# A change to a kernel

A Trainium2 kernel in raw Bass. Each change is traced through the code before it is run; then its result is given, and at the end why.

## The inputs

From the reference program:

~~~python
D_MODEL = 1024
BATCH = 1
SEQ = 256
DEPTH = 2
HEAD_DIM = 64
MOBA_HEADS = 8
SWA_HEADS = 8
SWA_KV_HEADS = 2
MOBA_WIDTH = MOBA_HEADS * HEAD_DIM
SWA_WIDTH = SWA_HEADS * HEAD_DIM
SWA_KV_WIDTH = SWA_KV_HEADS * HEAD_DIM
MIX_WIDTH = MOBA_WIDTH + SWA_WIDTH
IN_WIDTH = 3 * MOBA_WIDTH + SWA_WIDTH + 2 * SWA_KV_WIDTH
MOBA_BLOCK = 256
MOBA_TOPK = 3
MOBA_Q_CHUNK = 32
SWA_WINDOW = 128
D_FF = -(-8 * D_MODEL // (3 * 256)) * 256
ROPE_THETA = 10000.0
EPS = 1e-6
NEG_INF = -1e30
SPLIT_OFFSETS = [MOBA_WIDTH, 2 * MOBA_WIDTH, 3 * MOBA_WIDTH,
                 3 * MOBA_WIDTH + SWA_WIDTH, 3 * MOBA_WIDTH + SWA_WIDTH + SWA_KV_WIDTH]
kernel_name = "hymba_moba_swa_sink_sandwich_trunk"
_drawn_inputs = setup_inputs
def setup_inputs(seed: int = 0) -> dict:
    key = jax.random.key(seed)
    ks = jax.random.split(key, 16)
    f32 = jnp.float32
    def nrm(k, shape, scale):
        return jax.random.normal(k, shape, f32) * scale
    def gain(k, width):
        return 1.0 + 0.05 * jax.random.normal(k, (DEPTH, width), f32)
    return {
        "x": jax.random.normal(ks[0], (BATCH, SEQ, D_MODEL), f32),
        "w_in": nrm(ks[1], (DEPTH, D_MODEL, IN_WIDTH), D_MODEL ** -0.5),
        "b_in": nrm(ks[2], (DEPTH, IN_WIDTH), 0.02),
        "w_out": nrm(ks[3], (DEPTH, MIX_WIDTH, D_MODEL), MIX_WIDTH ** -0.5),
        "g_attn_pre": gain(ks[4], D_MODEL),
        "g_attn_post": gain(ks[5], D_MODEL),
        "g_moba_out": gain(ks[6], MOBA_WIDTH),
        "g_swa_out": gain(ks[7], SWA_WIDTH),
        "attn_sinks": nrm(ks[8], (DEPTH, SWA_HEADS), 0.5),
        "g_ffn_pre": gain(ks[9], D_MODEL),
        "g_ffn_post": gain(ks[10], D_MODEL),
        "w_gate": nrm(ks[11], (DEPTH, D_MODEL, D_FF), D_MODEL ** -0.5),
        "w_up": nrm(ks[12], (DEPTH, D_MODEL, D_FF), D_MODEL ** -0.5),
        "w_down": nrm(ks[13], (DEPTH, D_FF, D_MODEL), D_FF ** -0.5),
    }
def setup_inputs(seed=0):
    import zlib
    import numpy as np
    out = dict(_drawn_inputs(seed))
    spreads = {}
    factors = {'attn_sinks': 3.348}
    for name, (base, spread) in spreads.items():
        noise = np.random.default_rng([zlib.crc32(name.encode()), seed]).standard_normal(out[name].shape)
        drawn = base * np.exp(spread * noise) if base else spread * noise
        out[name] = __import__('jax').numpy.asarray(drawn.astype(out[name].dtype))
    for name, factor in factors.items():
        out[name] = (out[name] * factor).astype(out[name].dtype)
    return out
~~~

## The kernel

This version passes the check below. Parts that the changes do not touch are left out, as marked.

~~~python
from contextlib import ExitStack
import concourse.bass as bass
from concourse import mybir
F32 = mybir.dt.float32
F32R = mybir.dt.float32r
BF16 = mybir.dt.bfloat16
ACT = mybir.ActivationFunctionType
ALU = mybir.AluOpType
AX = mybir.AxisListType
P = 128
D = 1024
T = 2
SEQ = P * T
HEAD = 64
HEADS = 8
GROUP = HEADS * HEAD
KV = 2 * HEAD
IN = 4 * GROUP + 2 * KV
FF = 2816
BANK = 512
SCALE = HEAD ** -0.5
EPS = 1e-6
NEG = -1e30
MOBA, SWA = 0, 1
BLOCK = 2048
BLOCKS = [("in", 0, 8, 3 * GROUP + GROUP, 256)]
for col in (3 * GROUP, GROUP, 0, 2 * GROUP):
    BLOCKS += [("in", k, 4, col, BANK) for k in (0, 4)]
FIRST_OUT = len(BLOCKS)
BLOCKS += [("out", k, 4, col, BANK) for k in (4, 0) for col in (0, BANK)]
FIRST_FFN = len(BLOCKS)
FFN_CHUNKS = -(-FF // BANK)
# ... lines 33 to 35 left out
FIRST_DOWN = len(BLOCKS)
KF = FF // P
KF_OWN = 20
BLOCKS += [("down", k, 2, 0, D) for k in range(0, KF, 2)]
NB = len(BLOCKS)
PROJ_COLS = [(4 * GROUP, 256), (3 * GROUP, BANK), (GROUP, BANK), (0, BANK), (2 * GROUP, BANK)]
RAW = 3
SLOTS = 4
SKIP_AT = 38
def slot(b, slots=SLOTS):
    return b % slots if b < SKIP_AT else (b - NB) % slots
def before(b, slots=SLOTS):
    c = b - 1
    while slot(c % NB, slots) != slot(b, slots):
        c -= 1
    return c
def freed_by(b):
    needs = [max(before(x) for x in range(c + 1)) for c in range(NB)]
    return [c for c in range(NB) if needs[c] == b]
def completes(b, t):
    m, k0, nk, col, n = BLOCKS[b]
    if m == "down":
        return [("down", t, c) for c in range(2)] if k0 + nk == KF else []
    if m == "out":
        return [("out", t, col // BANK)] if k0 == 0 else []
    if k0 + nk < D // P:
        return []
    return [("proj", (b + 1) // 2, t)] if m == "in" else [(m, col // BANK, t)]
ROUNDS = [(0, (0, 1, 2, 3)), (1, (0, 1)), (1, (2, 3))]
class Order:
    def __init__(self, names):
        self.names = list(names)
        self.at = {n: i for i, n in enumerate(self.names)}
        self.n = len(self.names)
        self.said = 0
    def tick(self, name):
        assert self.names[self.said % self.n] == name, (self.names[self.said % self.n], name)
        self.said += 1
    def before(self, L, name):
        return L * self.n + self.at[name]
    def done(self, L, name):
        return L * self.n + self.at[name] + 1
HOLDS = [[] for _ in range(8)]
# ... lines 79 to 102 left out
HOLDS[7] += [("ft", c, 1) for c in range(FFN_CHUNKS)]
BANK_OF = {name: b for b in range(8) for name in HOLDS[b]}
def trunk(nc, x_in, w_in, b_in, w_out, g_attn_pre, g_attn_post, g_moba, g_swa, sinks_in,
          g_ffn_pre, g_ffn_post, w_gate, w_up, w_down, cos_in, sin_in, out):
    depth = w_in.shape[0]
    weights = {"in": w_in, "out": w_out, "gate": w_gate, "up": w_up, "down": w_down}
    with ExitStack() as ctx:
        def sb(name, shape, dt=F32):
            return ctx.enter_context(nc.sbuf_tensor(name, shape, dt))
        def sem(name):
            return ctx.enter_context(nc.semaphore(name))
        x = sb("x", [P, T, D])
        actT = {s: sb("actT_" + s, [P, D // P, SEQ], F32R) for s in "hl"}
        fT = {s: sb("fT_" + s, [P, KF_OWN, SEQ], F32R) for s in "hl"}
        raw = sb("raw", [P, RAW, BLOCK])
# ... lines 118 to 120 left out
        gain_a = sb("gain_a", [P, D])
        gain_b = sb("gain_b", [P, D])
        work = sb("work", [P, 11, BANK])
        stage = [work[:, t, :] for t in range(T)]
# ... lines 125 to 127 left out
        o = [work[:, 8 + t, :] for t in range(T)]
        rope_tmp = work[:, 10, :]
        y = [work[:, 0:2, :], work[:, 4:6, :]]
        silu = [work[:, 6 + t, :] for t in range(T)]
        f = [work[:, 8 + t, :] for t in range(T)]
        v = {MOBA: sb("v_moba", [P, T, GROUP]), SWA: sb("v_swa", [P, T, KV])}
        qT = {g: sb(f"qT_{g}", [P, 4, SEQ]) for g in (MOBA, SWA)}
# ... lines 135 to 137 left out
        masks = sb("masks", [P, 4, P], BF16)
# ... lines 139 to 151 left out
        junk = [[silu[t].bitcast(BF16) for t in range(T)], [rope_tmp.bitcast(BF16)] * T]
        bank = [ctx.enter_context(nc.psum_tensor(f"bank{b}", [P, BANK], F32)) for b in range(8)]
        x_in_done = [sem(f"x_in_done{t}") for t in range(T)]
        tables_in = sem("tables_in")
        bias_in = [sem(f"bias_in{n}") for n in range(2)]
        gain_ffn_in = sem("gain_ffn_in")
        sinks_loaded = sem("sinks_loaded")
        gain_a_in = sem("gain_a_in")
        gain_b_in = sem("gain_b_in")
        raw_in = [sem(f"raw_in{r}") for r in range(RAW)]
# ... lines 162 to 164 left out
        hi_ready = sem("hi_ready")
        lo_ready = sem("lo_ready")
        block_used = sem("block_used")
        full = [sem(f"full{b}") for b in range(8)]
        drained = [sem(f"drained{b}") for b in range(8)]
        hiT_ready = sem("hiT_ready")
        x_ready = sem("x_ready")
        rows_ready = sem("rows_ready")
# ... lines 173 to 187 left out
        HELD = [Order(names) for names in HOLDS]
        RAW_IN = [Order([b for b in range(NB) if slot(b, RAW) == n]) for n in range(RAW)]
        USED = Order([b for b in range(NB) if not completes(b, T - 1)])
        tiles = [(ph, t) for ph in range(2) for t in range(T)]
        X_READY, ROWS, SQ_X, R_X, R_Y = (Order(tiles) for _ in range(5))
        SQ_Y = Order([(ph, t, c) for ph, t in tiles for c in range(2)])
        groups = [(SWA, 0), (SWA, 1), (MOBA, 0), (MOBA, 1)]
        O_READY, R_O, O_SCALED = (Order(groups) for _ in range(3))
        ROTATED = Order([(0, 0), (1, 0), (0, 1), (1, 1), (2, 0), (2, 1), (3, 0), (3, 1)])
        rounds = [(g, r) for g in (SWA, MOBA) for r in range(3)]
        MAX = Order(rounds)
        PV = Order([(g, r, j) for g, r in rounds for j in range(2) if r == 1 or j == 0])
        SINK_ARG, SINK_EXP = Order([0, 1]), Order([0, 1])
        HIT = Order([("ht", 0, 0, 0), ("ht", 0, 0, 1), ("ht", 0, 1, 0), ("ht", 0, 1, 1), ("mix", SWA, 0),
                     ("mix", SWA, 1), ("mix", MOBA, 0), ("mix", MOBA, 1), ("ht", 1, 0, 0), ("ht", 1, 0, 1),
                     ("ht", 1, 1, 0), ("ht", 1, 1, 1)] + [("ft", c, t) for c in range(FFN_CHUNKS) for t in range(T)])
        def transposed(name):
            if name[0] == "ht":
                return actT, 4 * name[3], 4, name[2]
            if name[0] == "mix":
                return actT, 4 * name[1], 4, name[2]
            if 4 * name[1] < KF_OWN:
                return fT, 4 * name[1], 4, name[2]
            return actT, 4 * name[1] - KF_OWN, KF - 4 * name[1], name[2]
        def tokens(t):
            return slice(t * P, (t + 1) * P)
        def broadcast(row, width):
            return row.rearrange("(a n) -> a n", a=1).broadcast_to([P, width])
        block = ctx.enter_context(nc.Block())
        @block.sync
        def _(sp):
            def place_free(sem, count):
                sp.wait_ge(sem, count)
                sp.sem_inc(places_free, 1)
            def load_block(L, b, wait=True):
                m, k, nk, col, n = BLOCKS[b]
                r = slot(b, RAW)
                if wait:
                    place_free(lo_ready, L * NB + before(b, RAW) + 1)
                sp.dma_start(raw[:, r, :].rearrange("p (k n) -> p k n", k=nk),
                             weights[m][L, k * P:(k + nk) * P, col:col + n].rearrange("(k p) n -> p k n", p=P)
                             ).then_inc(raw_in[r], 16)
            def load_bias(L, ci):
                col, n = PROJ_COLS[ci]
                sp.dma_start(bias[:, ci % 2, 0:n], broadcast(b_in[L, col:col + n], n)).then_inc(bias_in[ci % 2], 16)
            def load_sinks(L):
                sp.dma_start(sinks[:].rearrange("p j i -> p (j i)"), broadcast(sinks_in[L], HEADS)
                             ).then_inc(sinks_loaded, 16)
            def projected(L, ci, t):
                name = ("proj", ci, t)
                place_free(drained[BANK_OF[name]], HELD[BANK_OF[name]].done(L, name) + 1)
            sp.dma_start(x[:, 0, :], x_in[0, 0:P, :]).then_inc(x_in_done[0], 16)
            sp.dma_start(gain_a[:], broadcast(g_attn_pre[0], D)).then_inc(gain_a_in, 16)
            load_block(0, 0, wait=False)
            load_block(0, 1, wait=False)
            load_block(0, 2, wait=False)
            load_bias(0, 0)
            sp.dma_start(x[:, 1, :], x_in[0, P:SEQ, :]).then_inc(x_in_done[1], 16)
            load_block(0, 3)
            sp.dma_start(cos[:], cos_in.rearrange("(t p) n -> p t n", p=P)).then_inc(tables_in, 16)
            sp.dma_start(sin[:], sin_in.rearrange("(t p) n -> p t n", p=P)).then_inc(tables_in, 16)
            load_sinks(0)
            load_bias(0, 1)
# ... lines 251 to 282 left out
            for t in range(T):
                sp.wait_ge(x_ready, X_READY.done(depth - 1, (1, t)))
                sp.dma_start(out[0, tokens(t), :], x[:, t, :]).then_inc(out_done, 16)
            sp.wait_ge(out_done, 16 * T)
        @block.gpsimd
        def _(pool):
            for b in range(8):
                pool.sem_inc(drained[b], 1)
            pool.sem_inc(block_used, USED.n)
            nc.gpsimd.memset(ident[:], 0.0).then_inc(const_ready, 1)
            nc.gpsimd.memset(ident16[:], 0.0).then_inc(const_ready, 1)
            nc.gpsimd.memset(masks[:], 0.0).then_inc(const_ready, 1)
            nc.gpsimd.memset(minus_half, -0.5).then_inc(const_ready, 1)
            nc.gpsimd.memset(eps, EPS).then_inc(const_ready, 1)
            pool.wait_ge(const_ready, 5)
            for m in (ident, ident16):
                nc.gpsimd.affine_select(out=m[:], in_=m[:], compare_op=ALU.not_equal, fill=1.0, base=0,
# ... lines 300 to 305 left out
            PER_LAYER = 20
            n_step = [0]
            def link(L, ins):
                n_step[0] += 1
                ins.then_inc(pool_step, 1)
                pool.wait_ge(pool_step, n_step[0])
            def rotate(L, ci, t):
# ... lines 313 to 327 left out
                if ci:
                    b = BANK_OF["qk", ci - 1, t]
                    pool.wait_ge(full[b], HELD[b].done(L, ("qk", ci - 1, t)))
                if (ci, t) != ROTATED.names[0]:
                    pool.wait_ge(rotated, ROTATED.before(L, (ci, t)))
                nc.gpsimd.tensor_tensor(dst[:, :, :, 0:half], x1, c, ALU.mult)
                nc.gpsimd.tensor_tensor(tmp[0], x2, s, ALU.mult)
# ... lines 335 to 337 left out
                nc.gpsimd.tensor_tensor(dst[:, :, :, half:HEAD], dst[:, :, :, half:HEAD], tmp[1], ALU.add
                                        ).then_inc(rotated, 1)
                ROTATED.tick((ci, t))
            def rms_x(L, ph, t):
                pool.wait_ge(squares_x, SQ_X.done(L, (ph, t)))
                nc.gpsimd.tensor_tensor(ss_x[:, t:t + 1], ss_x[:, t:t + 1], eps, ALU.add).then_inc(eps_added, 1)
                pool.wait_ge(eps_added, R_X.done(L, (ph, t)))
                nc.gpsimd.tensor_tensor(rstd_x[:, t:t + 1], ss_x[:, t:t + 1], minus_half, ALU.pow
                                        ).then_inc(rstd_x_ready, 1)
                R_X.tick((ph, t))
            def rms_y(L, ph, t):
                pool.wait_ge(squares_y, SQ_Y.done(L, (ph, t, 0)))
                link(L, nc.gpsimd.tensor_tensor(ss_y[:, t, 0:1], ss_y[:, t, 0:1], eps, ALU.add))
                pool.wait_ge(squares_y, SQ_Y.done(L, (ph, t, 1)))
                link(L, nc.gpsimd.tensor_tensor(ss_y[:, t, 0:1], ss_y[:, t, 0:1], ss_y[:, t, 1:2], ALU.add))
                nc.gpsimd.tensor_tensor(rstd_y[:, t:t + 1], ss_y[:, t, 0:1], minus_half, ALU.pow
                                        ).then_inc(rstd_y_ready, 1)
                R_Y.tick((ph, t))
            def rms_o(L, g, t):
                b = BANK_OF["pv", g, t]
                pool.wait_ge(drained[b], HELD[b].done(L, ("pv", g, t)) + 1)
                link(L, nc.gpsimd.tensor_tensor(ss_o[:, t:t + 1], ss_o[:, t:t + 1], eps, ALU.add))
                nc.gpsimd.tensor_tensor(rstd_o[:, t:t + 1], ss_o[:, t:t + 1], minus_half, ALU.pow
                                        ).then_inc(rstd_o_ready, 1)
                R_O.tick((g, t))
            pool.wait_ge(const_ready, 10)
            rms_x(0, 0, 0)
            pool.wait_ge(tables_in, 32)
            rms_x(0, 0, 1)
            for L in range(depth):
# ... lines 368 to 391 left out
        def _(act):
            def hi(L, b, wait=True):
                r = slot(b, RAW)
                act.wait_ge(raw_in[r], RAW_IN[r].done(L, b) * 16)
                last = before(b)
                if last < 0 and completes(last % NB, T - 1):
                    pass
                elif completes(last % NB, T - 1):
                    name = completes(last, T - 1)[-1]
                    act.wait_ge(full[BANK_OF[name]], HELD[BANK_OF[name]].done(L, name))
                elif wait:
                    act.wait_ge(block_used, USED.done(L, last % NB) + (USED.n if last >= 0 else 0))
                nc.scalar.activation(w["h"][:, slot(b), :], raw[:, r, :], ACT.Copy).then_inc(hi_ready, 1)
            def after(L, b):
                for c in freed_by(b):
                    hi(L, c)
            def hiT(L, name):
                b = BANK_OF[name]
                dst, k, nk, t = transposed(name)
                act.wait_ge(full[b], HELD[b].done(L, name))
                nc.scalar.activation(dst["h"][:, k:k + nk, tokens(t)],
                                     bank[b][:, 0:nk * P].rearrange("p (k n) -> p k n", k=nk), ACT.Copy
                                     ).then_inc(hiT_ready, 1)
                HIT.tick(name)
            def sum_x(L, ph, t):
                nc.scalar.activation(junk[ph][t], x[:, t, :], ACT.Square, scale=D ** -0.5,
                                     accum_out=ss_x[:, t:t + 1]).then_inc(squares_x, 1)
                SQ_X.tick((ph, t))
            def sum_y(L, ph, t, halves=(0, 1)):
                for c in halves:
                    name = ("down" if ph else "out", t, c)
                    b = BANK_OF[name]
                    act.wait_ge(full[b], HELD[b].done(L, name))
                    nc.scalar.activation(y[t][:, c, :], bank[b][:], ACT.Square, scale=D ** -0.5,
                                         accum_out=ss_y[:, t, c:c + 1]).then_inc(squares_y, 1)
                    SQ_Y.tick((ph, t, c))
            def keep_qk(L, ci, t):
                b = BANK_OF["qk", ci, t]
                act.wait_ge(full[b], HELD[b].done(L, ("qk", ci, t)))
                dst = (kT[SWA], qT[SWA], kT[MOBA], qT[MOBA])[ci]
                n = dst.shape[1]
                nc.scalar.activation(dst[:, :, tokens(t)], bank[b][:, 0:n * P].rearrange("p (i n) -> p i n", i=n),
                                     ACT.Copy).then_inc(drained[b], 1)
# ... lines 435 to 448 left out
            def keep_probsT(L, g, r):
                act.wait_ge(full[4], HELD[4].done(L, ("pt", g, r, 0)))
                if (g, r) != (SWA, 0):
                    pg, pr = rounds[rounds.index((g, r)) - 1]
                    act.wait_ge(probsT_used, PV.done(L, (pg, pr, 0)))
                nc.scalar.activation(probsT[:, 0, :], bank[4][:], ACT.Copy).then_inc(drained[4], 1)
            def sink_exps(L, t):
                act.wait_ge(sink_arg_ready, SINK_ARG.done(L, t))
                nc.scalar.activation(sink_exp[:], sink_exp[:], ACT.Exp).then_inc(sink_exp_ready, 1)
                SINK_EXP.tick(t)
            def sum_o(L, g, t):
                b = BANK_OF["pv", g, t]
                act.wait_ge(o_ready, O_READY.done(L, (g, t)))
                nc.scalar.activation(bank[b][:], o[t], ACT.Square, scale=GROUP ** -0.5, accum_out=ss_o[:, t:t + 1]
                                     ).then_inc(drained[b], 1)
            def silus(L, c, t):
                n = min(BANK, FF - c * BANK)
                b = BANK_OF["gate", c, t]
                act.wait_ge(full[b], HELD[b].done(L, ("gate", c, t)))
                if c == 0:
                    act.wait_ge(rstd_x_ready, R_X.done(L, (1, t)))
                else:
                    bu = BANK_OF["up", c - 1, t]
                    act.wait_ge(drained[bu], HELD[bu].done(L, ("up", c - 1, t)) + 1)
                nc.scalar.activation(silu[t][:, 0:n], bank[b][:, 0:n], ACT.Silu, scale=rstd_x[:, t:t + 1]
                                     ).then_inc(drained[b], 1)
            act.wait_ge(x_in_done[0], 16)
            sum_x(0, 0, 0)
            hiT(0, ("ht", 0, 0, 0))
            hi(0, 0, wait=False)
            hiT(0, ("ht", 0, 0, 1))
            hi(0, 1, wait=False)
            hi(0, 2, wait=False)
            act.wait_ge(x_in_done[1], 16)
            sum_x(0, 0, 1)
            hi(0, 3)
            for L in range(depth):
                hiT(L, ("ht", 0, 1, 0))
                hiT(L, ("ht", 0, 1, 1))
                keep_qk(L, 0, 0)
                keep_qk(L, 1, 0)
                after(L, 0)
# ... lines 491 to 576 left out
        def _(dve):
            PER_LAYER = 15
            n_step = [0]
            def link(L, ins):
                n_step[0] += 1
                ins.then_inc(dve_step, 1)
                dve.wait_ge(dve_step, n_step[0])
            def lo(L, b):
                dve.wait_ge(hi_ready, L * NB + b + 1)
                nc.vector.tensor_tensor(w["l"][:, slot(b), :], raw[:, slot(b, RAW), :],
                                        w["h"][:, slot(b), :].bitcast(F32), ALU.subtract).then_inc(lo_ready, 1)
            def after(L, b):
                for c in freed_by(b):
                    lo(L, c)
            def loT(L, name):
                b = BANK_OF[name]
                dst, k, nk, t = transposed(name)
                dve.wait_ge(hiT_ready, HIT.done(L, name))
                nc.vector.tensor_tensor(dst["l"][:, k:k + nk, tokens(t)],
                                        bank[b][:, 0:nk * P].rearrange("p (k n) -> p k n", k=nk),
                                        dst["h"][:, k:k + nk, tokens(t)].bitcast(F32), ALU.subtract
                                        ).then_inc(drained[b], 1)
            def scale_rows(L, ph, t):
                if ph == 0:
                    dve.wait_ge(gain_a_in, (L * 3 + 1) * 16)
                else:
                    dve.wait_ge(gain_ffn_in, (L + 1) * 16)
                gain = gain_ffn if ph else gain_a[:]
                nc.vector.tensor_tensor(y[t].rearrange("p a n -> p (a n)"), x[:, t, :], gain, ALU.mult
                                        ).then_inc(rows_ready, 1)
                ROWS.tick((ph, t))
            def project(L, ci, t):
                b = BANK_OF["proj", ci, t]
                n = PROJ_COLS[ci][1]
                if t == 0:
                    dve.wait_ge(bias_in[ci % 2], (L * (3 - ci % 2) + ci // 2 + 1) * 16)
                if ci == 0:
                    dve.wait_ge(rstd_x_ready, R_X.done(L, (0, t)))
                dve.wait_ge(full[b], HELD[b].done(L, ("proj", ci, t)))
                if 0 < ci < 4:
                    dve.wait_ge(rotated, ROTATED.done(L, (ci - 1, t)))
                dst = v[MOBA][:, t, :] if ci == 4 else stage[t][:, 0:n]
                if ci == 0:
                    n = KV
                    nc.vector.scalar_tensor_tensor(v[SWA][:, t, :], bank[b][:, KV:2 * KV], rstd_x[:, t:t + 1],
                                                   bias[:, 0, KV:2 * KV], ALU.mult, ALU.add)
                nc.vector.scalar_tensor_tensor(dst[:, 0:n], bank[b][:, 0:n], rstd_x[:, t:t + 1],
                                               bias[:, ci % 2, 0:n], ALU.mult, ALU.add).then_inc(drained[b], 1)
            def maxima(L, g, r):
                t, pairs = ROUNDS[r]
                n = len(pairs)
                i = slice(pairs[0], pairs[0] + n)
                for j in range(2):
                    dve.wait_ge(full[4 + j], HELD[4 + j].done(L, ("scores", g, r, j)))
                    ins = nc.vector.tensor_reduce(top[:, j, i], bank[4 + j][:].rearrange("p (i n) -> p i n", i=n),
                                                  AX.X, ALU.max)
                link(L, ins)
                if g == SWA:
                    if r == 0:
                        dve.wait_ge(sinks_loaded, (L + 1) * 16)
                    link(L, nc.vector.scalar_tensor_tensor(top[:, :, i], top[:, :, i], SCALE, sinks[:, :, i],
                                                           ALU.mult, ALU.max))
                    ins = nc.vector.tensor_scalar(neg_max[:, g, t, :, i], top[:, :, i], -1.0, None, ALU.mult)
                else:
                    ins = nc.vector.tensor_scalar(neg_max[:, g, t, :, i], top[:, :, i], -SCALE, None, ALU.mult)
                ins.then_inc(max_ready, 1)
                MAX.tick((g, r))
                if g == SWA and r != 1:
                    dve.wait_ge(max_ready, MAX.done(L, (g, r)))
                    nc.vector.tensor_tensor(sink_exp[:], sinks[:], neg_max[:, g, t, :, :], ALU.add
                                            ).then_inc(sink_arg_ready, 1)
                    SINK_ARG.tick(t)
            def keep_probsT(L, g, r):
                dve.wait_ge(full[5], HELD[5].done(L, ("pt", g, r, 1)))
                if (g, r) != (SWA, 0):
                    pg, pr = rounds[rounds.index((g, r)) - 1]
                    if pr != 1:
                        dve.wait_ge(full[7], HELD[7].done(L, ("pv", pg, ROUNDS[pr][0])))
                    else:
                        dve.wait_ge(probsT_used, PV.done(L, (pg, pr, 1)))
                nc.vector.tensor_copy(probsT[:, 1, :], bank[5][:]).then_inc(drained[5], 1)
# ... lines 658 to 669 left out
                O_READY.tick((g, t))
            def scale_o(L, g, t):
                if (g, t) == (SWA, 0):
                    dve.wait_ge(gain_a_in, (L * 3 + 3) * 16)
                dve.wait_ge(rstd_o_ready, R_O.done(L, (g, t)))
                nc.vector.scalar_tensor_tensor(o[t], o[t], rstd_o[:, t:t + 1], gain_a[:, g * GROUP:(g + 1) * GROUP],
                                               ALU.mult, ALU.mult).then_inc(o_scaled, 1)
                O_SCALED.tick((g, t))
            def scale_y(L, ph, t):
                for c in range(2):
                    name = ("down" if ph else "out", t, c)
                    b = BANK_OF[name]
                    if (t, c) == (0, 0):
                        dve.wait_ge(gain_b_in, (L * 2 + ph + 1) * 16)
                    dve.wait_ge(squares_y, SQ_Y.done(L, (ph, t, c)))
                    nc.vector.tensor_tensor(y[t][:, c, :], bank[b][:], gain_b[:, c * BANK:(c + 1) * BANK], ALU.mult
                                            ).then_inc(drained[b], 1)
            def update_x(L, ph, t):
                b = BANK_OF["down" if ph else "out", t, 1]
                dve.wait_ge(drained[b], HELD[b].done(L, ("down" if ph else "out", t, 1)) + 1)
                dve.wait_ge(rstd_y_ready, R_Y.done(L, (ph, t)))
                nc.vector.scalar_tensor_tensor(x[:, t, :], y[t].rearrange("p a n -> p (a n)"), rstd_y[:, t:t + 1],
                                               x[:, t, :], ALU.mult, ALU.add).then_inc(x_ready, 1)
                X_READY.tick((ph, t))
            def swiglu(L, c, t):
                n = min(BANK, FF - c * BANK)
                b = BANK_OF["up", c, t]
                dve.wait_ge(full[b], HELD[b].done(L, ("up", c, t)))
                bg = BANK_OF["gate", c, t]
                dve.wait_ge(drained[bg], HELD[bg].done(L, ("gate", c, t)) + 1)
                if c:
                    bt = BANK_OF["ft", c - 1, t]
                    dve.wait_ge(full[bt], HELD[bt].done(L, ("ft", c - 1, t)))
                nc.vector.scalar_tensor_tensor(f[t][:, 0:n], bank[b][:, 0:n], rstd_x[:, t:t + 1], silu[t][:, 0:n],
                                               ALU.mult, ALU.mult).then_inc(drained[b], 1)
            dve.wait_ge(x_in_done[0], 16)
            scale_rows(0, 0, 0)
            loT(0, ("ht", 0, 0, 0))
            lo(0, 0)
            loT(0, ("ht", 0, 0, 1))
            lo(0, 1)
            lo(0, 2)
            dve.wait_ge(x_in_done[1], 16)
            scale_rows(0, 0, 1)
            for L in range(depth):
                project(L, 0, 0)
                lo(L, 3)
                project(L, 1, 0)
                loT(L, ("ht", 0, 1, 0))
                loT(L, ("ht", 0, 1, 1))
                project(L, 0, 1)
                after(L, 0)
                after(L, 1)
                maxima(L, SWA, 0)
                project(L, 1, 1)
                after(L, 2)
                keep_probsT(L, SWA, 0)
                after(L, 3)
                project(L, 2, 0)
# ... lines 729 to 815 left out
        def _(pe):
            def claim(L, name):
                b = BANK_OF[name]
                HELD[b].tick(name)
                pe.wait_ge(drained[b], HELD[b].before(L, name) + 1)
                return bank[b]
            def landed(L, name):
                b = BANK_OF[name]
                pe.wait_ge(drained[b], HELD[b].done(L, name) + 1)
            def multiply(L, t, b, halves=(0, 1)):
                m, k0, nk, col, n = BLOCKS[b]
                first = k0 == (4 if m == "out" else 0)
                final = completes(b, t)
                if m == "in":
                    names = [("proj", (b + 1) // 2, t)]
                elif m == "down":
                    names = [("down", t, c) for c in range(2)]
                elif m == "out":
                    names = [("out", t, col // BANK)]
                else:
                    names = [(m, col // BANK, t)]
                if halves[0] == 0:
                    if t == 0:
                        pe.wait_ge(lo_ready, L * NB + b + 1)
                    if first:
                        for name in names:
                            claim(L, name)
                left, at = (fT, k0) if m == "down" else (actT, k0)
                if m == "down" and k0 >= KF_OWN:
                    left, at = actT, k0 - KF_OWN
                n = min(n, BANK)
                right = {s: w[s][:, slot(b), :].rearrange("p (k n) -> p k n", k=nk) for s in "hl"}
                steps = [(k, s, r, name) for k in range(halves[0] * nk // 2, (halves[-1] + 1) * nk // 2)
                         for s, r in (("h", "h"), ("h", "l"), ("l", "h")) for name in names]
                if final:
                    steps.sort(key=lambda step: names.index(step[3]))
                for k, s, r, name in steps:
                    c = name[2] if m == "down" else 0
                    ins = nc.tensor.matmul(bank[BANK_OF[name]][:, 0:n], left[s][:, at + k, tokens(t)],
                                           right[r][:, k, c * BANK:c * BANK + n],
                                           start=first and k == 0 and (s, r) == ("h", "h"),
                                           stop=name in final and k == nk - 1 and (s, r) == ("l", "h"))
                    if name in final and k == nk - 1 and (s, r) == ("l", "h"):
                        ins.then_inc(full[BANK_OF[name]], 1)
                if t == T - 1 and halves[-1] == 1 and not final:
                    ins.then_inc(block_used, 1)
                    USED.tick(b)
            def transpose(L, name, src, n):
                out_ = claim(L, name)
                for q in range(n):
                    ins = nc.tensor.transpose(out_[:, q * P:(q + 1) * P], src(q), ident[:])
                ins.then_inc(full[BANK_OF[name]], 1)
            def rows(L, ph, t):
                pe.wait_ge(rows_ready, ROWS.done(L, (ph, t)))
                for half in range(2):
                    transpose(L, ("ht", ph, t, half), lambda q: y[t][:, half, q * P:(q + 1) * P], 4)
            def qk(L, ci, t):
                pe.wait_ge(rotated, ROTATED.done(L, (ci, t)))
                transpose(L, ("qk", ci, t), lambda q: roped[t][:, q * P:(q + 1) * P], 1 if ci == 0 else 4)
            def scores(L, g, r):
                t, pairs = ROUNDS[r]
                keys = P * (t + 1)
                last_q, last_k = (("qk", 1, t), ("qk", 0, t)) if g == SWA else (("qk", 3, t), ("qk", 2, t))
                for name in (last_q, last_k):
                    landed(L, name)
                for j in range(2):
                    out_ = claim(L, ("scores", g, r, j))
                    if t == 0:
                        mask = masks[:, 1:2, :]
                    elif g == MOBA:
                        mask = masks[:, 0:2, :]
                    else:
                        mask = masks[:, 2:4, :]
                    mask = mask.rearrange("p a n -> p (a n)").unsqueeze(1).broadcast_to([P, len(pairs), keys])
                    nc.tensor.matmul(out_[:].rearrange("p (i n) -> p i n", i=len(pairs)), ident16[:], mask,
                                     start=True, stop=False)
                for n, i in enumerate(pairs):
                    for j in range(2):
                        side = slice(j * HEAD, (j + 1) * HEAD)
                        last = n == len(pairs) - 1
                        ins = nc.tensor.matmul(bank[4 + j][:, n * keys:(n + 1) * keys], qT[g][side, i, tokens(t)],
                                               kT[g][side, i if g == MOBA else 0, 0:keys], start=False, stop=last)
                        if last:
                            ins.then_inc(full[4 + j], 1)
            def probs_transposed(L, g, r, j):
                pe.wait_ge(drained[4 + j], HELD[4 + j].done(L, ("scores", g, r, j)) + 1)
                transpose(L, ("pt", g, r, j), lambda q: probs[:, j, q * P:(q + 1) * P], 4)
# ... lines 903 to 924 left out
            def mix(L, g, t):
                pe.wait_ge(o_scaled, O_SCALED.done(L, (g, t)))
                transpose(L, ("mix", g, t), lambda q: o[t][:, q * P:(q + 1) * P], 4)
            def f_transposed(L, c, t):
                b = BANK_OF["up", c, t]
                pe.wait_ge(drained[b], HELD[b].done(L, ("up", c, t)) + 1)
                transpose(L, ("ft", c, t), lambda q: f[t][:, q * P:(q + 1) * P], min(4, KF - 4 * c))
            def rows_landed(L, ph, t):
                for half in range(2):
                    landed(L, ("ht", ph, t, half))
            pe.wait_ge(const_ready, 10)
            rows(0, 0, 0)
            for L in range(depth):
                rows_landed(L, 0, 0)
                multiply(L, 0, 0)
                multiply(L, 0, 1)
                multiply(L, 0, 2)
                rows(L, 0, 1)
                qk(L, 0, 0)
                multiply(L, 0, 3)
                rows_landed(L, 0, 1)
                multiply(L, 1, 0)
                qk(L, 1, 0)
                multiply(L, 1, 1)
                multiply(L, 1, 2)
                scores(L, SWA, 0)
                multiply(L, 1, 3)
                qk(L, 0, 1)
                multiply(L, 0, 4, (0,))
                probs_transposed(L, SWA, 0, 0)
# ... lines 955 to 1064 left out
def kernel(**inputs):
# ... lines 1066 to 1071 left out
    arrays = {n: np.ascontiguousarray(inputs[n]) for n in names}
    steps = np.arange(0, HEAD, 2, dtype=np.float32) / np.float32(HEAD)
    inverse = np.float32(1.0) / np.float32(10000.0) ** steps
    angle = np.arange(SEQ, dtype=np.float32)[:, None] * inverse[None, :]
    arrays["rope_cos"] = np.cos(angle)
    arrays["rope_sin"] = np.sin(angle)
    args = [nc.dram_tensor("in_" + n, a.shape, mybir.dt.from_np(a.dtype), kind="ExternalInput").ap()
            for n, a in arrays.items()]
    args.append(nc.dram_tensor("out", (1, SEQ, D), F32, kind="ExternalOutput").ap())
    trunk(nc, *args)
# ... lines 1082 to 1084 left out
~~~

## The check

Each version is built for the chip and then run in the instruction-level simulator with its race detector on. The run must end, and the outputs must be finite and agree with the reference within bounds. A version can fail by a data race, a semaphore race, a deadlock, NaN or inf, wrong values, a read of memory that it has not written, or a refusal by the build. The simulator fills memory that was never written with NaN and refuses most reads of bytes that still belong to an earlier tile.

## Change 1, to the kernel above

~~~diff
--- before.py
+++ after.py
@@ -103,7 +103,7 @@
 HOLDS[7] += [("ft", c, 1) for c in range(FFN_CHUNKS)]
 BANK_OF = {name: b for b in range(8) for name in HOLDS[b]}
 def trunk(nc, x_in, w_in, b_in, w_out, g_attn_pre, g_attn_post, g_moba, g_swa, sinks_in,
-          g_ffn_pre, g_ffn_post, w_gate, w_up, w_down, cos_in, sin_in, out):
+          g_ffn_pre, g_ffn_post, w_gate, w_up, w_down, cos_in, sin_in, xT_in, gT_in, out):
     depth = w_in.shape[0]
     weights = {"in": w_in, "out": w_out, "gate": w_gate, "up": w_up, "down": w_down}
     with ExitStack() as ctx:
@@ -128,6 +128,8 @@
         o = [work[:, 8 + t, :] for t in range(T)]
         rope_tmp = work[:, 10, :]
         y = [work[:, 0:2, :], work[:, 4:6, :]]
+        xT = [work[:, 4 + 2 * t:6 + 2 * t, :].rearrange("p a (k n) -> p (a k) n", n=P) for t in range(T)]
+        gT = sb("gT", [P, D // P])
         silu = [work[:, 6 + t, :] for t in range(T)]
         f = [work[:, 8 + t, :] for t in range(T)]
         v = {MOBA: sb("v_moba", [P, T, GROUP]), SWA: sb("v_swa", [P, T, KV])}
@@ -152,6 +154,14 @@
         junk = [[silu[t].bitcast(BF16) for t in range(T)], [rope_tmp.bitcast(BF16)] * T]
         bank = [ctx.enter_context(nc.psum_tensor(f"bank{b}", [P, BANK], F32)) for b in range(8)]
         x_in_done = [sem(f"x_in_done{t}") for t in range(T)]
+        xT_in_done = [sem(f"xT_in_done{t}") for t in range(T)]
+        gT_in_done = sem("gT_in_done")
+        first_half_in = sem("first_half_in")
+        xT_scaled = [sem(f"xT_scaled{t}") for t in range(T)]
+        hiT_first = [sem(f"hiT_first{t}") for t in range(T)]
+        loT_first = [sem(f"loT_first{t}") for t in range(T)]
+        hi_half = sem("hi_half")
+        lo_half = sem("lo_half")
         tables_in = sem("tables_in")
         bias_in = [sem(f"bias_in{n}") for n in range(2)]
         gain_ffn_in = sem("gain_ffn_in")
@@ -236,11 +246,20 @@
             def projected(L, ci, t):
                 name = ("proj", ci, t)
                 place_free(drained[BANK_OF[name]], HELD[BANK_OF[name]].done(L, name) + 1)
-            sp.dma_start(x[:, 0, :], x_in[0, 0:P, :]).then_inc(x_in_done[0], 16)
-            sp.dma_start(gain_a[:], broadcast(g_attn_pre[0], D)).then_inc(gain_a_in, 16)
-            load_block(0, 0, wait=False)
+            def load_first(half):
+                m, k, nk, col, n = BLOCKS[0]
+                k = half * nk // 2
+                sp.dma_start(raw[:, 0, half * BLOCK // 2:(half + 1) * BLOCK // 2].rearrange("p (k n) -> p k n", n=n),
+                             weights[m][0, k * P:(k + nk // 2) * P, col:col + n].rearrange("(k p) n -> p k n", p=P)
+                             ).then_inc(raw_in[0] if half else first_half_in, 16)
+            sp.dma_start(xT[0], xT_in[0]).then_inc(xT_in_done[0], 16)
+            sp.dma_start(gT[:], gT_in).then_inc(gT_in_done, 16)
+            load_first(0)
+            sp.dma_start(xT[1], xT_in[1]).then_inc(xT_in_done[1], 16)
+            load_first(1)
             load_block(0, 1, wait=False)
             load_block(0, 2, wait=False)
+            sp.dma_start(x[:, 0, :], x_in[0, 0:P, :]).then_inc(x_in_done[0], 16)
             load_bias(0, 0)
             sp.dma_start(x[:, 1, :], x_in[0, P:SEQ, :]).then_inc(x_in_done[1], 16)
             load_block(0, 3)
@@ -289,6 +308,16 @@
             for b in range(8):
                 pool.sem_inc(drained[b], 1)
             pool.sem_inc(block_used, USED.n)
+            for t in range(T):
+                for half in range(2):
+                    b = BANK_OF["ht", 0, t, half]
+                    HELD[b].tick(("ht", 0, t, half))
+                    pool.sem_inc(full[b], 1)
+                    pool.sem_inc(drained[b], 1)
+                    HIT.tick(("ht", 0, t, half))
+                    pool.sem_inc(hiT_ready, 1)
+                ROWS.tick((0, t))
+                pool.sem_inc(rows_ready, 1)
             nc.gpsimd.memset(ident[:], 0.0).then_inc(const_ready, 1)
             nc.gpsimd.memset(ident16[:], 0.0).then_inc(const_ready, 1)
             nc.gpsimd.memset(masks[:], 0.0).then_inc(const_ready, 1)
@@ -338,6 +367,12 @@
                 nc.gpsimd.tensor_tensor(dst[:, :, :, half:HEAD], dst[:, :, :, half:HEAD], tmp[1], ALU.add
                                         ).then_inc(rotated, 1)
                 ROTATED.tick((ci, t))
+            def scale_first(t):
+                for half in range(2):
+                    k = slice(4 * half, 4 * half + 4)
+                    nc.gpsimd.tensor_tensor(xT[t][:, k, :], xT[t][:, k, :],
+                                            gT[:, k].unsqueeze(2).broadcast_to([P, 4, P]), ALU.mult
+                                            ).then_inc(xT_scaled[t], 1)
             def rms_x(L, ph, t):
                 pool.wait_ge(squares_x, SQ_X.done(L, (ph, t)))
                 nc.gpsimd.tensor_tensor(ss_x[:, t:t + 1], ss_x[:, t:t + 1], eps, ALU.add).then_inc(eps_added, 1)
@@ -361,6 +396,9 @@
                                         ).then_inc(rstd_o_ready, 1)
                 R_O.tick((g, t))
             pool.wait_ge(const_ready, 10)
+            pool.wait_ge(gT_in_done, 16)
+            pool.wait_ge(xT_in_done[1], 16)
+            scale_first(1)
             rms_x(0, 0, 0)
             pool.wait_ge(tables_in, 32)
             rms_x(0, 0, 1)
@@ -402,6 +440,18 @@
                 elif wait:
                     act.wait_ge(block_used, USED.done(L, last % NB) + (USED.n if last >= 0 else 0))
                 nc.scalar.activation(w["h"][:, slot(b), :], raw[:, r, :], ACT.Copy).then_inc(hi_ready, 1)
+            def hi_early(b, half):
+                if (b, half) == (0, 0):
+                    act.wait_ge(first_half_in, 16)
+                elif (b, half) in ((0, 1), (1, 0)):
+                    act.wait_ge(raw_in[b], 16)
+                part = slice(half * BLOCK // 2, (half + 1) * BLOCK // 2)
+                nc.scalar.activation(w["h"][:, b, part], raw[:, b, part], ACT.Copy
+                                     ).then_inc(hi_ready if half else hi_half, 1)
+            def hiT_early(t, half):
+                act.wait_ge(xT_scaled[t], half + 1)
+                k = slice(4 * half, 4 * half + 4)
+                nc.scalar.activation(actT["h"][:, k, tokens(t)], xT[t][:, k, :], ACT.Copy).then_inc(hiT_first[t], 1)
             def after(L, b):
                 for c in freed_by(b):
                     hi(L, c)
@@ -414,7 +464,8 @@
                                      ).then_inc(hiT_ready, 1)
                 HIT.tick(name)
             def sum_x(L, ph, t):
-                nc.scalar.activation(junk[ph][t], x[:, t, :], ACT.Square, scale=D ** -0.5,
+                into = junk[ph][t] if (L, ph) != (0, 0) else stage[t].bitcast(BF16)
+                nc.scalar.activation(into, x[:, t, :], ACT.Square, scale=D ** -0.5,
                                      accum_out=ss_x[:, t:t + 1]).then_inc(squares_x, 1)
                 SQ_X.tick((ph, t))
             def sum_y(L, ph, t, halves=(0, 1)):
@@ -472,19 +523,24 @@
                     act.wait_ge(drained[bu], HELD[bu].done(L, ("up", c - 1, t)) + 1)
                 nc.scalar.activation(silu[t][:, 0:n], bank[b][:, 0:n], ACT.Silu, scale=rstd_x[:, t:t + 1]
                                      ).then_inc(drained[b], 1)
+            hiT_early(0, 0)
+            hiT_early(0, 1)
+            hi_early(0, 0)
+            hiT_early(1, 0)
+            hi_early(0, 1)
+            hiT_early(1, 1)
+            hi_early(1, 0)
+            hi_early(1, 1)
+            hi(0, 2, wait=False)
             act.wait_ge(x_in_done[0], 16)
             sum_x(0, 0, 0)
-            hiT(0, ("ht", 0, 0, 0))
-            hi(0, 0, wait=False)
-            hiT(0, ("ht", 0, 0, 1))
-            hi(0, 1, wait=False)
-            hi(0, 2, wait=False)
             act.wait_ge(x_in_done[1], 16)
             sum_x(0, 0, 1)
             hi(0, 3)
             for L in range(depth):
-                hiT(L, ("ht", 0, 1, 0))
-                hiT(L, ("ht", 0, 1, 1))
+                if L:
+                    hiT(L, ("ht", 0, 1, 0))
+                    hiT(L, ("ht", 0, 1, 1))
                 keep_qk(L, 0, 0)
                 keep_qk(L, 1, 0)
                 after(L, 0)
@@ -588,6 +644,25 @@
             def after(L, b):
                 for c in freed_by(b):
                     lo(L, c)
+            def lo_early(b, half):
+                dve.wait_ge(hi_ready if half else hi_half, b + 1)
+                part = slice(half * BLOCK // 2, (half + 1) * BLOCK // 2)
+                nc.vector.tensor_tensor(w["l"][:, b, part], raw[:, b, part], w["h"][:, b, part].bitcast(F32),
+                                        ALU.subtract).then_inc(lo_ready if half else lo_half, 1)
+            def scale_early(t):
+                dve.wait_ge(xT_in_done[t], 16)
+                dve.wait_ge(gT_in_done, 16)
+                for half in range(2):
+                    k = slice(4 * half, 4 * half + 4)
+                    nc.vector.tensor_tensor(xT[t][:, k, :], xT[t][:, k, :],
+                                            gT[:, k].unsqueeze(2).broadcast_to([P, 4, P]), ALU.mult
+                                            ).then_inc(xT_scaled[t], 1)
+            def loT_early(t, half):
+                k = slice(4 * half, 4 * half + 4)
+                dve.wait_ge(hiT_first[t], half + 1)
+                nc.vector.tensor_tensor(actT["l"][:, k, tokens(t)], xT[t][:, k, :],
+                                        actT["h"][:, k, tokens(t)].bitcast(F32), ALU.subtract
+                                        ).then_inc(loT_first[t], 1)
             def loT(L, name):
                 b = BANK_OF[name]
                 dst, k, nk, t = transposed(name)
@@ -598,7 +673,7 @@
                                         ).then_inc(drained[b], 1)
             def scale_rows(L, ph, t):
                 if ph == 0:
-                    dve.wait_ge(gain_a_in, (L * 3 + 1) * 16)
+                    dve.wait_ge(gain_a_in, L * 3 * 16)
                 else:
                     dve.wait_ge(gain_ffn_in, (L + 1) * 16)
                 gain = gain_ffn if ph else gain_a[:]
@@ -670,7 +745,7 @@
                 O_READY.tick((g, t))
             def scale_o(L, g, t):
                 if (g, t) == (SWA, 0):
-                    dve.wait_ge(gain_a_in, (L * 3 + 3) * 16)
+                    dve.wait_ge(gain_a_in, (L * 3 + 2) * 16)
                 dve.wait_ge(rstd_o_ready, R_O.done(L, (g, t)))
                 nc.vector.scalar_tensor_tensor(o[t], o[t], rstd_o[:, t:t + 1], gain_a[:, g * GROUP:(g + 1) * GROUP],
                                                ALU.mult, ALU.mult).then_inc(o_scaled, 1)
@@ -702,27 +777,39 @@
                     dve.wait_ge(full[bt], HELD[bt].done(L, ("ft", c - 1, t)))
                 nc.vector.scalar_tensor_tensor(f[t][:, 0:n], bank[b][:, 0:n], rstd_x[:, t:t + 1], silu[t][:, 0:n],
                                                ALU.mult, ALU.mult).then_inc(drained[b], 1)
-            dve.wait_ge(x_in_done[0], 16)
-            scale_rows(0, 0, 0)
-            loT(0, ("ht", 0, 0, 0))
-            lo(0, 0)
-            loT(0, ("ht", 0, 0, 1))
-            lo(0, 1)
+            scale_early(0)
+            loT_early(0, 0)
+            loT_early(0, 1)
+            lo_early(0, 0)
+            loT_early(1, 0)
+            lo_early(0, 1)
+            loT_early(1, 1)
+            lo_early(1, 0)
+            lo_early(1, 1)
             lo(0, 2)
-            dve.wait_ge(x_in_done[1], 16)
-            scale_rows(0, 0, 1)
             for L in range(depth):
-                project(L, 0, 0)
-                lo(L, 3)
-                project(L, 1, 0)
-                loT(L, ("ht", 0, 1, 0))
-                loT(L, ("ht", 0, 1, 1))
-                project(L, 0, 1)
-                after(L, 0)
-                after(L, 1)
-                maxima(L, SWA, 0)
-                project(L, 1, 1)
-                after(L, 2)
+                if L == 0:
+                    project(L, 0, 0)
+                    project(L, 0, 1)
+                    lo(L, 3)
+                    project(L, 1, 0)
+                    after(L, 0)
+                    project(L, 1, 1)
+                    after(L, 1)
+                    after(L, 2)
+                    maxima(L, SWA, 0)
+                else:
+                    project(L, 0, 0)
+                    lo(L, 3)
+                    project(L, 1, 0)
+                    loT(L, ("ht", 0, 1, 0))
+                    loT(L, ("ht", 0, 1, 1))
+                    project(L, 0, 1)
+                    after(L, 0)
+                    after(L, 1)
+                    maxima(L, SWA, 0)
+                    project(L, 1, 1)
+                    after(L, 2)
                 keep_probsT(L, SWA, 0)
                 after(L, 3)
                 project(L, 2, 0)
@@ -834,9 +921,11 @@
                     names = [("out", t, col // BANK)]
                 else:
                     names = [(m, col // BANK, t)]
+                if t == 0 and L == 0 and b == 1 and halves == (0,):
+                    pe.wait_ge(lo_half, 2)
+                elif t == 0 and (halves[0] == 0 or (L == 0 and b == 1)):
+                    pe.wait_ge(lo_ready, L * NB + b + 1)
                 if halves[0] == 0:
-                    if t == 0:
-                        pe.wait_ge(lo_ready, L * NB + b + 1)
                     if first:
                         for name in names:
                             claim(L, name)
@@ -860,6 +949,28 @@
                 if t == T - 1 and halves[-1] == 1 and not final:
                     ins.then_inc(block_used, 1)
                     USED.tick(b)
+            def first_block(t, half):
+                name = ("proj", 0, t)
+                nk, n = BLOCKS[0][2], BLOCKS[0][4]
+                if half == 0:
+                    claim(0, name)
+                right = {s: w[s][:, 0, :].rearrange("p (k n) -> p k n", k=nk) for s in "hl"}
+                for s, r in (("h", "h"), ("l", "h"), ("h", "l")):
+                    pe.wait_ge((loT_first if s == "l" else hiT_first)[t], half + 1)
+                    if r == "l":
+                        pe.wait_ge(lo_ready if half else lo_half, 1)
+                    else:
+                        pe.wait_ge(hi_ready if half else hi_half, 1)
+                    for k in range(half * nk // 2, (half + 1) * nk // 2):
+                        last = k == nk - 1 and r == "l"
+                        ins = nc.tensor.matmul(bank[BANK_OF[name]][:, 0:n], actT[s][:, k, tokens(t)], right[r][:, k, :],
+                                               start=k == 0 and (s, r) == ("h", "h"), stop=last)
+                if last:
+                    ins.then_inc(full[BANK_OF[name]], 1)
+            def warm(n):
+                for _ in range(n):
+                    nc.tensor.matmul(bank[5][:], masks[:, 1, :], masks[:].rearrange("p a n -> p (a n)"),
+                                     start=True, stop=True)
             def transpose(L, name, src, n):
                 out_ = claim(L, name)
                 for q in range(n):
@@ -933,22 +1044,37 @@
                 for half in range(2):
                     landed(L, ("ht", ph, t, half))
             pe.wait_ge(const_ready, 10)
-            rows(0, 0, 0)
+            warm(8)
+            for half in range(2):
+                for t in range(T):
+                    first_block(t, half)
             for L in range(depth):
-                rows_landed(L, 0, 0)
-                multiply(L, 0, 0)
-                multiply(L, 0, 1)
-                multiply(L, 0, 2)
-                rows(L, 0, 1)
-                qk(L, 0, 0)
-                multiply(L, 0, 3)
-                rows_landed(L, 0, 1)
-                multiply(L, 1, 0)
-                qk(L, 1, 0)
-                multiply(L, 1, 1)
-                multiply(L, 1, 2)
-                scores(L, SWA, 0)
-                multiply(L, 1, 3)
+                if L == 0:
+                    for half in range(2):
+                        for t in range(T):
+                            multiply(L, t, 1, (half,))
+                    multiply(L, 0, 2)
+                    qk(L, 0, 0)
+                    multiply(L, 1, 2)
+                    multiply(L, 0, 3)
+                    qk(L, 1, 0)
+                    multiply(L, 1, 3)
+                    scores(L, SWA, 0)
+                else:
+                    rows_landed(L, 0, 0)
+                    multiply(L, 0, 0)
+                    multiply(L, 0, 1)
+                    multiply(L, 0, 2)
+                    rows(L, 0, 1)
+                    qk(L, 0, 0)
+                    multiply(L, 0, 3)
+                    rows_landed(L, 0, 1)
+                    multiply(L, 1, 0)
+                    qk(L, 1, 0)
+                    multiply(L, 1, 1)
+                    multiply(L, 1, 2)
+                    scores(L, SWA, 0)
+                    multiply(L, 1, 3)
                 qk(L, 0, 1)
                 multiply(L, 0, 4, (0,))
                 probs_transposed(L, SWA, 0, 0)
@@ -1075,6 +1201,8 @@
     angle = np.arange(SEQ, dtype=np.float32)[:, None] * inverse[None, :]
     arrays["rope_cos"] = np.cos(angle)
     arrays["rope_sin"] = np.sin(angle)
+    arrays["x_transposed"] = np.ascontiguousarray(arrays["x"].reshape(T, P, D // P, P).transpose(0, 3, 2, 1))
+    arrays["g_first_transposed"] = np.ascontiguousarray(arrays["g_attn_pre"][0].reshape(D // P, P).T)
     args = [nc.dram_tensor("in_" + n, a.shape, mybir.dt.from_np(a.dtype), kind="ExternalInput").ap()
             for n, a in arrays.items()]
     args.append(nc.dram_tensor("out", (1, SEQ, D), F32, kind="ExternalOutput").ap())
~~~

### Trace

**Step 1. The diff in order.**
- Signature and `kernel`: adds `xT_in`, `gT_in`, from `x_transposed` and `g_first_transposed`.
- Buffers: `xT[t]` over `work[4+2t:6+2t]`; `gT` is new and takes 32 bytes per partition.
- Nine new semaphores, counting per-tile ones.
- SP: block 0 loads in halves, `xT` and `gT` load, `x[0]` moves later, and the first `gain_a` load goes.
- Pool: credits for four `ht` names and two rows, `scale_first(1)`.
- ACT: `hi_early`, `hiT_early`; the first `sum_x` junk goes to `stage`.
- DVE: early scale and lo functions, `gain_a_in` counts less 16, layer 0 reordered.
- PE: half waits for block 1, `first_block`, `warm(8)` on `bank[5]`, layer 0 reordered.

**Step 2. Inputs.** `x` reshaped to (2,128,8,128) and transposed (0,3,2,1) is (tile, feature in chunk, chunk, token). `xT_in[0]` is [128,8,128]. `xT[0]` merges two rows of 512 into eight chunks of 128, the same shape. `gT_in` is [128,8]. The dictionary appends them after cos and sin, matching the signature. This closes.

**Step 3. Who scales each tile?** DVE calls only `scale_early(0)`; Pool calls only `scale_first(1)`, after `gT_in_done` 16 and `xT_in_done[1]` 16. ACT waits `xT_scaled[t] >= half + 1`, and each tile's semaphore has one incrementing engine. DVE's `loT_early` waits `hiT_first[t]`, which follows the scale. The GpSimd operands are SBUF float32 only. Every access has its edge.

**Step 4. Block 0 and 1 halves.** `first_half_in` reaches 16 for half 0, `raw_in[0]` reaches 16 for half 1. Block 3, the next in raw place 0, needs 32 by `RAW_IN`, and its load adds that 16. `hi_half` goes 1 (block 0), 2 (block 1); `hi_ready` goes 1, 2, then 3 with `hi(0, 2)`. `lo_early(b, 0)` waits `hi_half >= b+1`, and the second half waits `hi_ready >= b+1`. `lo_half` and `lo_ready` follow likewise. The reload of raw place 0 waits `lo_ready >= 1`, given by `lo_early(0, 1)`, which follows `lo_early(0, 0)` in the DVE queue, and both had waited for ACT's reads.

**Step 5. PE on these halves.** `first_block` visits (half 0,t0), (0,t1), (1,t0), (1,t1). Block 0 has nk=8, so half 0 covers k 0..3. Only k=0 of h,h has `start`; the last h,l step at k=7 increments `full`. Each product waits for its two operand parts. Block 1 has nk=4: k 0,1 wait `lo_half >= 2`, k 2,3 wait `lo_ready >= 2`. `USED.tick(1)` comes once, at t=1, half 1. Reuse of w place 0 by block 4 waits `full` of ("proj",0,1), issued last. These counts hold.

**Step 6. Can `sum_x` into `stage[t]` collide with `project`?** The write is 1024 bf16, exactly 2 KiB. `project(0,0,t)` waits `R_X.done(0,(0,t))`; Pool gives that after `squares_x`, which `sum_x` increments. Both t have the wait because ci is 0. The move also keeps ACT off `work[6:8]`, where `xT[1]` lives. The edge is complete.

**Step 7. Gains.** Formerly one initial load, two group loads, one next-layer load: 1, 3, 4. Now 2 and 3 in layer 0, 5 in layer 1. `scale_o` waits L*3+2 and `scale_rows` L*3, so 32, then 48, then 80. This agrees with the old constants less one. The exact load lines are left out.

**Step 8. Credits.** Pool gives `full[b]` and `drained[b]` one each per `ht` name, `hiT_ready` 4 and `rows_ready` 2, before `const_ready`, on which PE waits at 10. The later incrementers of these semaphores run after work that depends on PE, so the increments are ordered. `HELD[b].tick` asserts that each `ht` name is met in its bank's order; `HOLDS` lines 79 to 102 are left out, so no verdict rests there. The reordered proj and qk claims depend on the same lines.

**Step 9. DVE order in layer 0.** `project(0,0)`, `project(0,1)`, `lo 3`, `project(1,0)`, `after(0)`, `project(1,1)`, `after(1)`, `after(2)`, `maxima`. `project(1,0)` needs PE block 2, which needs `lo_ready` 3, already given. PE block 3 needs 4, given by `lo(L, 3)`. ACT's `keep_qk(1,0)` needs `rotated`, which follows `project(1,0)`, so `hi(4)` can run for `after(0)`. Could `after(2)` before `maxima` wait on an ACT `hi` placed behind the first exponentials? ACT lines 491 onward are left out; this remains a possible cycle only.

**Step 10. `warm(8)`.** The lines are `nc.tensor.matmul(bank[5][:], masks[:, 1, :], masks[:].rearrange(...), start=True, stop=True)`. The shapes are [128,128] by [128,512], one full 2 KiB bank, legal. `const_ready` 10 precedes it, so `masks` is written. Bank 5 has had no other engine's access yet, and later PE work there is in queue order.

What values does it multiply? `scores` adds `ident16` times `masks[:, 1:2, :]` to the t=0 scores, so block 1 is the causal mask: row p is a query, and columns above p must be blocked. `NEG = -1e30` is the only mask constant printed; the fill line itself is left out, but `maxima` and the softmax have no other printed masking. The Trainium skill says a matmul computes `lhsT.T @ rhs`, so out[m,n] sums masks[p,1,m]·masks[p,a,n] over p. For m=127, a=1, n=127, p=0 both factors are -1e30, and the product is 1e60. float32 ends near 3.4e38. Accumulation is float32, so the word is +inf. All terms are non-negative, hence inf and never NaN.

**Step 11. Does that inf travel?** No reader of the warm result exists, and the next owner of bank 5 starts with `start=True`, which overwrites by the skill's PSUM page. The outputs are therefore untouched. The existing mask product was harmless because one factor was the identity, leaving -1e30 finite. The new product makes eight PE instructions whose outputs are infinite, on every schedule.

**Step 12. Weighing.** The early path's semaphores, halves and junk move close on printed lines. Two questions rest on omitted lines: the bank order and ACT's order around `after(2)`. What the printed lines give with most certainty is the overflow in `warm(8)`, reached before any block is multiplied. The forecast is inf on the way, at the first warm matmul. If intermediate infinities that nobody reads are tolerated, the version would likely pass.

Verdict before the run: it produces NaN or inf (chance of passing: 42 in 100).

### Result

The version passed the check. It also gave the right result on a Trainium2 chip.

## Why change 1 passed

A near version failed with a data race:

~~~text
RaceCondition: Single-core race (core 0)
READ(raw) without proper synchronization with prior op WRITE(raw) that updates raw_in0 to 16, but this READ only waited on raw_in0 >= 0. The prior op is SDMA packets on HWDGE queue of SP (qSPDynamicHW) engines 0,1,2,3,4,5,6,7,8,9,10,11,12,13,14,15 (#4 on engine 0).
Prior Instruction I-56 :  SP DMACopy out=[dt.float32@raw_set+1024:[[6144, 128], [256, 4], [1, 256]]] in=[dt.float32@in_w_in_set+1181696:[[2304, 128], [294912, 4], [1, 256]]] queue=qSPDynamicHW mode=Copy oob_is_err=True cce_op=AluOpType.bypass single_packet=False ant_dge_precooked=True  update:S[raw_in0]+=16
[cut]
~~~

From that version to this one:

~~~diff
--- before.py
+++ after.py
@@ -444,5 +444,5 @@
                 if (b, half) == (0, 0):
                     act.wait_ge(first_half_in, 16)
-                elif half == b:
+                elif (b, half) in ((0, 1), (1, 0)):
                     act.wait_ge(raw_in[b], 16)
                 part = slice(half * BLOCK // 2, (half + 1) * BLOCK // 2)
@@ -793,6 +793,6 @@
                     project(L, 0, 1)
                     lo(L, 3)
+                    project(L, 1, 0)
                     after(L, 0)
-                    project(L, 1, 0)
                     project(L, 1, 1)
                     after(L, 1)
~~~

The easiest place to break is the split load of block 0. `load_first(1)` signals `raw_in[0]`, while `load_first(0)` signals only `first_half_in`. In the passing version `elif (b, half) in ((0, 1), (1, 0)):` makes `hi_early(0, 1)` wait for 16 on `raw_in[0]` and `hi_early(1, 0)` for 16 on `raw_in[1]`. `hi_early(1, 1)` needs no wait of its own: it follows `hi_early(1, 0)` on ACT.

The near version's `elif half == b:` waits only for (1, 1), since (0, 0) is taken earlier. I-56 writes `raw` at +1024, 4 chunks of 256, which is half 1 of block 0, and the read "only waited on raw_in0 >= 0". The message does not print the reader; it is likely `hi_early(0, 1)`. The rule, that a wait on the load's full increment orders a read behind the load, comes from the message and from the Trainium skill's DMA page.

The second hunk guards a cycle: with `after(L, 0)` before `project(L, 1, 0)`, DVE's `lo` of block 4 waits for an ACT `hi` behind `keep_qk(L, 1, 0)`. That needs the rotation of `project(L, 1, 0)`.

The trace in hindsight. Step 12 decided wrongly. It built on step 10, which took `nc.tensor.matmul(bank[5][:], masks[:, 1, :], ...)` to leave inf. That is likely arithmetic, though no run shows the value. Step 12 made it the failure without checking whether the check looks there: its text demands that the outputs be finite. Step 11 had already found that nobody reads the result. The printed `scores` shows it: for round 0 its mask matmul with `start=True` covers 4 x 128 = 512 columns of the bank, and `first_block` and `multiply` likewise start their groups afresh. So the printed code pointed to a pass.

Step 1 miscounts: the diff adds twelve semaphores under eight names, not nine.

Step 4 gave the `raw_in[0]` value but never ran the `elif` for all four pairs or said what covers (1, 0) and (1, 1). The near version broke in that `elif`; the write in its message is the one that (0, 1) must wait for. Step 9 did find why `project(1, 0)` must precede `after(0)`.

To carry over. When a load is split into halves with separate semaphores, run the wait condition for every (block, half) pair and name the wait or earlier wait on the same queue that covers each. For a warm-up matmul, follow its result to a reader before calling an infinite value a failure.
